# A change to a kernel

A Trainium2 kernel in Tile. Each change is traced through the code before it is run; then its result is given, and at the end why.

## The reference

~~~python
import math
import jax, jax.numpy as jnp
from jax import lax
import numpy as np
D_MODEL = 1024
BATCH = 1
SEQ = 1024
DEPTH = 1
HEAD_DIM = 64
DIL_GROUPS = ((128, 1), (512, 4), (2048, 16))
N_GROUPS = 3
HEADS_PER_GROUP = 4
N_ATTN_HEADS = N_GROUPS * HEADS_PER_GROUP
ATTN_W = N_ATTN_HEADS * HEAD_DIM
ATTN_OUT_W = HEADS_PER_GROUP * HEAD_DIM
BLK = 128
SGU_CHUNK = 128
SGU_GROUPS = 4
SGU_W = 512
SGU_GROUP_W = SGU_W // SGU_GROUPS
N_BRANCH = 2
IN_W = 3 * ATTN_W + 2 * SGU_W + N_BRANCH * D_MODEL
MEM_LEN = 256
MEM_HEADS = 4
MEM_HEAD_DIM = 128
MEM_W = MEM_HEADS * MEM_HEAD_DIM
D_FF = -(-8 * D_MODEL // (3 * 256)) * 256
EPS = 1e-6
kernel_name = "hybrid_dilated_attn_sgu_gated_block"
def rmsnorm(x, g):
    xf = x.astype(jnp.float32)
    r = lax.rsqrt(jnp.mean(xf * xf, axis=-1, keepdims=True) + EPS)
    return (xf * r * g.astype(jnp.float32)).astype(x.dtype)
def alibi_slopes_grouped():
    def pow2(n):
        start = 2.0 ** (-8.0 / n)
        return [start ** (i + 1) for i in range(n)]
    n = N_ATTN_HEADS
    if math.log2(n).is_integer():
        s = pow2(n)
    else:
        c = 2 ** int(math.floor(math.log2(n)))
        s = pow2(c) + pow2(2 * c)[0::2][: n - c]
    s = np.array(sorted(s, reverse=True), dtype=np.float32)
    return s.reshape(N_GROUPS, HEADS_PER_GROUP)
def dilated_causal_window_attention(q, k, v, slopes, window, dilation):
    B, S, H, Dh = q.shape
    n_back = window // dilation
    assert n_back <= BLK
    sub_len = -(-S // dilation)
    L = -(-sub_len // BLK) * BLK
    S_pad = L * dilation
    nb = L // BLK
    def to_blocks(t):
        t = jnp.pad(t, ((0, 0), (0, S_pad - S), (0, 0), (0, 0)))
        t = t.reshape(B, nb, BLK, dilation, H, Dh)
        return t.transpose(0, 3, 4, 1, 2, 5)
    def with_prev(t):
        prev = jnp.pad(t, ((0, 0), (0, 0), (0, 0), (1, 0), (0, 0), (0, 0)))[:, :, :, :-1]
        return jnp.concatenate([prev, t], axis=4)
    qb = to_blocks(q)
    kk = with_prev(to_blocks(k))
    vv = with_prev(to_blocks(v))
    s = jnp.einsum('brhnqd,brhnkd->brhnqk', qb, kk).astype(jnp.float32) * (Dh ** -0.5)
    steps = (np.arange(BLK)[:, None] + BLK) - np.arange(2 * BLK)[None, :]
    band = (steps >= 0) & (steps <= n_back)
    no_prev = (np.arange(nb)[:, None, None] == 0) & (np.arange(2 * BLK)[None, None, :] < BLK)
    valid = band[None] & ~no_prev
    dist = jnp.asarray((np.clip(steps, 0, None) * dilation).astype(np.float32))
    bias = -jnp.asarray(slopes)[:, None, None, None] * dist[None, None]
    s = jnp.where(jnp.asarray(valid), s + bias, -jnp.inf)
    mx = jnp.max(s, axis=-1, keepdims=True)
    e = jnp.exp(s - mx)
    den = jnp.sum(e, axis=-1, keepdims=True)
    o = jnp.einsum('brhnqk,brhnkd->brhnqd', e, vv.astype(jnp.float32)) / den
    lse = (mx + jnp.log(den))[..., 0]
    o = o.transpose(0, 3, 4, 1, 2, 5).reshape(B, S_pad, H, Dh)[:, :S]
    lse = lse.transpose(0, 3, 4, 1, 2).reshape(B, S_pad, H)[:, :S]
    return o, lse
def spatial_gating(uv, w_s, b_s, g):
    B, S, _ = uv.shape
    z = jax.nn.gelu(uv)
    u, v = jnp.split(z, 2, axis=-1)
    v = rmsnorm(v, g)
    v = v.reshape(B, S // SGU_CHUNK, SGU_CHUNK, SGU_GROUPS, SGU_GROUP_W)
    mixed = jnp.einsum('gts,bnsgc->bntgc', jnp.tril(w_s), v) + b_s.T[:, :, None]
    return u * mixed.reshape(B, S, SGU_W)
def memory_cross_attention(c, m, w_q, w_kv, w_o):
    B, S, _ = c.shape
    M = m.shape[1]
    q = (c @ w_q).reshape(B, S, MEM_HEADS, MEM_HEAD_DIM)
    kv = (m @ w_kv).reshape(B, M, 2, MEM_HEADS, MEM_HEAD_DIM)
    k, v = kv[:, :, 0], kv[:, :, 1]
    s = jnp.einsum('bshd,bmhd->bhsm', q, k).astype(jnp.float32) * (MEM_HEAD_DIM ** -0.5)
    p = jax.nn.softmax(s, axis=-1)
    o = jnp.einsum('bhsm,bmhd->bshd', p, v.astype(jnp.float32)).astype(c.dtype)
    return o.reshape(B, S, MEM_W) @ w_o
def setup_inputs(seed: int = 0) -> dict:
    key = jax.random.key(seed)
    ks = jax.random.split(key, 24)
    f32 = jnp.float32
    def nrm(k, shape, scale):
        return jax.random.normal(k, shape, f32) * scale
    def gain(k, shape):
        return 1.0 + 0.02 * jax.random.normal(k, shape, f32)
    L = DEPTH
    return {
        "x": nrm(ks[0], (BATCH, SEQ, D_MODEL), 1.0),
        "mem": nrm(ks[1], (BATCH, MEM_LEN, D_MODEL), 1.0),
        "g_mix": gain(ks[2], (L, D_MODEL)),
        "w_in": nrm(ks[3], (L, D_MODEL, IN_W), D_MODEL ** -0.5),
        "b_gate": nrm(ks[4], (L, N_BRANCH * D_MODEL), 0.1),
        "w_sgu_spatial": nrm(ks[5], (L, SGU_GROUPS, SGU_CHUNK, SGU_CHUNK), 0.5 * SGU_CHUNK ** -0.5),
        "b_sgu_spatial": 1.0 + nrm(ks[6], (L, SGU_GROUPS, SGU_CHUNK), 0.1),
        "g_sgu": gain(ks[7], (L, SGU_W)),
        "w_branch_attn": nrm(ks[8], (L, ATTN_OUT_W, D_MODEL), ATTN_OUT_W ** -0.5),
        "w_branch_sgu": nrm(ks[9], (L, SGU_W, D_MODEL), SGU_W ** -0.5),
        "w_out": nrm(ks[10], (L, D_MODEL, D_MODEL), D_MODEL ** -0.5),
        "g_cross": gain(ks[11], (L, D_MODEL)),
        "g_mem": gain(ks[12], (L, D_MODEL)),
        "w_q_cross": nrm(ks[13], (L, D_MODEL, MEM_W), D_MODEL ** -0.5),
        "w_kv_cross": nrm(ks[14], (L, D_MODEL, 2 * MEM_W), D_MODEL ** -0.5),
        "w_o_cross": nrm(ks[15], (L, MEM_W, D_MODEL), MEM_W ** -0.5),
        "g_ffn": gain(ks[16], (L, D_MODEL)),
        "w_gate_up": nrm(ks[17], (L, D_MODEL, 2 * D_FF), D_MODEL ** -0.5),
        "w_down": nrm(ks[18], (L, D_FF, D_MODEL), D_FF ** -0.5),
        "g_final": gain(ks[19], (D_MODEL,)),
    }
def reference(x, mem, g_mix, w_in, b_gate, w_sgu_spatial, b_sgu_spatial, g_sgu,
              w_branch_attn, w_branch_sgu, w_out, g_cross, g_mem, w_q_cross,
              w_kv_cross, w_o_cross, g_ffn, w_gate_up, w_down, g_final):
    B, S, D = x.shape
    slopes = alibi_slopes_grouped()
    h = x
    for l in range(DEPTH):
        a = rmsnorm(h, g_mix[l])
        proj = a @ w_in[l]
        q, k, v, uv, gl = jnp.split(
            proj, [ATTN_W, 2 * ATTN_W, 3 * ATTN_W, 3 * ATTN_W + 2 * SGU_W], axis=-1)
        q = q.reshape(B, S, N_GROUPS, HEADS_PER_GROUP, HEAD_DIM)
        k = k.reshape(B, S, N_GROUPS, HEADS_PER_GROUP, HEAD_DIM)
        v = v.reshape(B, S, N_GROUPS, HEADS_PER_GROUP, HEAD_DIM)
        outs, lses = [], []
        for gi, (win, dil) in enumerate(DIL_GROUPS):
            o, lse = dilated_causal_window_attention(
                q[:, :, gi], k[:, :, gi], v[:, :, gi], slopes[gi], win, dil)
            outs.append(o)
            lses.append(lse)
        outs = jnp.stack(outs)
        alpha = jax.nn.softmax(jnp.stack(lses), axis=0)
        y_attn = jnp.sum(alpha[..., None] * outs, axis=0).reshape(B, S, ATTN_OUT_W).astype(x.dtype)
        y_sgu = spatial_gating(uv, w_sgu_spatial[l], b_sgu_spatial[l], g_sgu[l])
        gates = jax.nn.sigmoid((gl + b_gate[l]).astype(jnp.float32)).astype(x.dtype)
        gates = gates.reshape(B, S, N_BRANCH, D)
        merged = (gates[:, :, 0] * (y_attn @ w_branch_attn[l])
                  + gates[:, :, 1] * (y_sgu @ w_branch_sgu[l]))
        h = h + merged @ w_out[l]
        c = rmsnorm(h, g_cross[l])
        m = rmsnorm(mem, g_mem[l])
        h = h + memory_cross_attention(c, m, w_q_cross[l], w_kv_cross[l], w_o_cross[l])
        f = rmsnorm(h, g_ffn[l])
        gt, up = jnp.split(f @ w_gate_up[l], 2, axis=-1)
        h = h + (jax.nn.silu(gt) * up) @ w_down[l]
    return rmsnorm(h, g_final)
_drawn_inputs = setup_inputs
def setup_inputs(seed=0):
    import zlib
    import numpy as np
    out = dict(_drawn_inputs(seed))
    spreads = {}
    factors = {'g_mix': 5.16,
     'b_gate': 3.449,
     'g_sgu': 8.0,
     'g_cross': 8.0,
     'g_mem': 8.0,
     'g_ffn': 11.137,
     'g_final': 8.031}
    for name, (base, spread) in spreads.items():
        noise = np.random.default_rng([zlib.crc32(name.encode()), seed]).standard_normal(out[name].shape)
        drawn = base * np.exp(spread * noise) if base else spread * noise
        out[name] = __import__('jax').numpy.asarray(drawn.astype(out[name].dtype))
    for name, factor in factors.items():
        out[name] = (out[name] * factor).astype(out[name].dtype)
    return out
~~~

## The kernel

This version passes the check below. Parts that the changes do not touch are left out, as marked.

~~~python
from contextlib import ExitStack
import concourse.bass as bass
import concourse.tile as tile
from concourse import mybir
from concourse.masks import make_identity
from concourse._compat import with_exitstack
F32 = mybir.dt.float32
F32R = mybir.dt.float32r
I32 = mybir.dt.int32
AF = mybir.ActivationFunctionType
ALU = mybir.AluOpType
PSUM = bass.MemoryType.PSUM
P = 128
D = 1024
S = 1024
NK = D // P
NT = S // P
HALF = 512
HD = 64
GROUPS = 3
HPG = 4
ATTN_W = 768
SGU_W = 512
MEM = 256
MH = 4
MEM_W = 512
FF = 2816
NJ = FF // P
EPS = 1e-6
MASKED = 1e30
class Order:
    def __init__(self, limit):
        self.now = 0.0
        self.limit = limit
        self.live = []
        self.waiting = []
    def spawn(self, gen, delay=0.0, key=None):
        self.waiting.append([self.now + delay, gen, key])
    def _advance(self, th):
        try:
            cost, lat = next(th[1])
            self.now += cost
            th[0] = self.now + lat
        except StopIteration:
            self.live.remove(th)
    def _chains(self):
        while True:
            while self.waiting and len(self.live) < self.limit:
                self.live.append(self.waiting.pop(0))
            for th in self.live:
                if th[0] <= self.now:
                    self._advance(th)
                    break
            else:
                return
    def run(self, main):
        for cost, _ in main:
            self.now += cost
            self._chains()
        self.join()
    def busy(self, key=None):
        return any(key is None or th[2] == key for th in self.live + self.waiting)
    def join(self, key=None):
        while self.busy(key):
            self._chains()
            if self.live:
                self.now = max(self.now, min(th[0] for th in self.live))
# ... lines 68 to 93 left out
):
    nc = tc.nc
    const = ctx.enter_context(tc.tile_pool(name="const", bufs=1))
    small = ctx.enter_context(tc.tile_pool(name="small", bufs=2))
    big = ctx.enter_context(tc.tile_pool(name="big", bufs=8))
    heap = ctx.enter_context(tc.tile_pool(name="heap", bufs=20))
    wst = ctx.enter_context(tc.tile_pool(name="wst", bufs=3))
    whl = ctx.enter_context(tc.tile_pool(name="whl", bufs=4))
    wk = ctx.enter_context(tc.tile_pool(name="wk", bufs=8))
    pp = ctx.enter_context(tc.tile_pool(name="pp", bufs=8, space=PSUM))
    dram = ctx.enter_context(tc.tile_pool(name="dram", bufs=1, space=bass.MemoryType.DRAM))
    def H(name, dt=F32, shape=(P, 1024)):
        return heap.tile(list(shape), dt, name=name, tag="h")
    def BIG(name, shape):
        return big.tile(list(shape), F32R, name=name, tag="b")
    def W(name, dt=F32, shape=(P, 512)):
        return wk.tile(list(shape), dt, name=name, tag="w")
    def PS(name="ps", shape=(P, 512)):
        return pp.tile(list(shape), F32, name=name, tag="p")
    def split(src, hi, lo, pin=False, eng=None):
        i = nc.scalar.activation(hi, src, AF.Copy)
        if pin:
            tc.keep_in_program_order(i)
        (eng or nc.vector).tensor_sub(lo, src, hi.bitcast(F32))
    def load(srcs):
        st = wst.tile([P, 1024], F32, name="wst", tag="st")
        n = 0
        for s in srcs:
            _, k, c = s.shape
            nc.sync.dma_start(st[:, n:n + k * c].rearrange("p (k c) -> p k c", c=c), s)
            n += k * c
        return st, n
    def load_split(srcs, shape, dst=None, eng=None):
        ld = load(srcs)
        yield
        st, n = ld
        if dst is None:
            wh = whl.tile([P, 1024], F32R, name="wh", tag="hi")
            wl = whl.tile([P, 1024], F32R, name="wl", tag="lo")
            dst = (wh, wl)
        split(st[:, :n], dst[0][:, :n], dst[1][:, :n], eng=eng)
        k, c = shape
        yield tuple(d[:, :n].rearrange("p (k c) -> p k c", c=c) for d in dst)
    def cols(w, c0, n, k0=0, k1=NK):
        return w[0, k0 * P:k1 * P, c0:c0 + n].rearrange("(k p) c -> p k c", p=P)
    def mm3(ps, terms, t):
        n = len(terms)
        for i, (lh, ll, rh, rl) in enumerate(terms):
            nc.tensor.matmul(ps, lhsT=lh, rhs=rh, start=(i == 0), stop=False)
            nc.tensor.matmul(ps, lhsT=lh, rhs=rl, start=False, stop=False)
            nc.tensor.matmul(ps, lhsT=ll, rhs=rh, start=False, stop=(i == n - 1))
            yield 3 * t, 0.0
    ident = const.tile([P, P], F32, name="ident")
    make_identity(nc, ident)
    def rsqrt(ss, n, count):
        t = [small.tile([P, 8], F32, name=f"rt{i}", tag=f"rt{i}")[:, :n] for i in range(3)]
        ms, y, q = t
        yi = small.tile([P, 8], I32, name="ryi", tag="ryi")[:, :n]
        nc.vector.tensor_scalar(ms, ss, 1.0 / count, EPS, op0=ALU.mult, op1=ALU.add)
        nc.vector.tensor_scalar(yi, ms.bitcast(I32), 1, None, op0=ALU.logical_shift_right)
        nc.vector.tensor_scalar(y.bitcast(I32), yi, -1, 0x5F3759DF, op0=ALU.mult, op1=ALU.add)
        for _ in range(3):
            nc.vector.tensor_mul(q, y, y)
            nc.vector.scalar_tensor_tensor(q, q, -0.5, ms, op0=ALU.mult, op1=ALU.mult)
            nc.vector.scalar_tensor_tensor(y, q, 1.5, y, op0=ALU.add, op1=ALU.mult)
        return y
    def neg_rsqrt(ss, n):
        ms = [small.tile([P, 2], F32, name=f"nm{i}", tag=f"nm{i}") for i in range(3)]
        yi = small.tile([P, 2], I32, name="nyi", tag="nyi")
        y = small.tile([P, 2], F32, name="ny", tag="ny", bufs=4)
        q = small.tile([P, 2], F32, name="nq", tag="nq")
# ... lines 165 to 177 left out
    def norm_rows(srcs, hn=None, pin=False):
        n = len(srcs)
        ss = small.tile([P, 8], F32, name="ss", tag="ss")
        hn = hn or [H("hn") for _ in srcs]
        for i, s in enumerate(srcs):
            a = nc.scalar.activation(hn[i], s, AF.Square, accum_out=ss[:, i:i + 1])
            if pin:
                tc.keep_in_program_order(a)
        r = neg_rsqrt(ss[:, :n], n)
        for i, s in enumerate(srcs):
            nc.vector.tensor_scalar(hn[i], s, r[:, i:i + 1], None, op0=ALU.mult)
        return hn
    def turn(hn, g, dst):
        for kk in range(4):
            ps = PS("psT")
            for k2 in range(2):
                for i in range(2):
                    k = 2 * kk + k2
                    nc.tensor.transpose(ps[:, k2 * 256 + i * P:k2 * 256 + (i + 1) * P],
                                        hn[i][:, k * P:(k + 1) * P], ident)
            hi, lo = dst(kk)
            for k2 in range(2):
                gc = colc[:, g + 2 * kk + k2:g + 2 * kk + k2 + 1]
                p = ps[:, k2 * 256:(k2 + 1) * 256]
                nc.scalar.activation(hi[:, k2], p, AF.Copy, scale=gc)
                nc.vector.scalar_tensor_tensor(lo[:, k2], p, gc, hi[:, k2].bitcast(F32),
                                               op0=ALU.mult, op1=ALU.subtract)
            yield 0.44, 0.3
    def norm_T(srcs, g, dst, lat=5.0, hn=None, pin=False):
        hn = norm_rows(srcs, hn, pin)
        yield 0.0, lat
        yield from turn(hn, g, dst)
    G_MIX, G_CROSS, G_MEM, G_FFN = 20, 28, 36, 44
    order = Order(4)
    T512, T256, T128 = 0.2135, 0.107, 0.107
    plan = []
    def plan_w(*items):
        plan.extend(items)
    ready_w = []
    def start_w():
        g = plan.pop(0)()
        next(g)
        return g
    def next_w(ahead=2):
        while plan and len(ready_w) < 1 + ahead:
            ready_w.append(next(start_w()))
        return ready_w.pop(0)
    def chunk(w, c0, eng=None):
        return lambda: load_split([cols(w, c0, P)], (NK, P), eng=eng)
    def chunk256(w, c0, i, eng=None):
        return lambda: load_split([cols(w, c0, 256, 4 * i, 4 * i + 4)], (4, 256), eng=eng)
    def rows(w, k):
        return lambda: load_split([w[0, k * P:(k + 1) * P, :][:, None, :]], (1, 1024))
    def qk_col(g, pr, which):
        return which * ATTN_W + (g * HPG + 2 * pr) * HD
    GATE0 = 3 * ATTN_W + 2 * SGU_W
    SGU0 = 3 * ATTN_W
    QK_PAIRS = [(g, pr) for g in range(GROUPS) for pr in range(2)]
    GATES = D // P
    for g in range(GROUPS):
        plan_w(*[chunk256(w_in, 2 * ATTN_W + g * 256, i, eng=nc.gpsimd if g < 2 else None) for i in range(2)])
    for ch in range(2):
        plan_w(*[chunk256(w_in, SGU0 + SGU_W + ch * 256, i) for i in range(2)])
    def plan_wino(w, *cs):
        plan_w(*[lambda c=c: wino_weights(w, *c) for c in cs])
    plan_wino(w_in, *[(qk_col(g, pr, 0), qk_col(g, pr, 1)) for g, pr in QK_PAIRS])
    plan_wino(w_in, *[(SGU0 + j * P, SGU0 + (j + 1) * P) for j in (0, 2)])
    plan_wino(w_in, *[(GATE0 + j * P, GATE0 + D + j * P) for j in range(GATES)])
    plan_w(*[chunk(w_kv_cross, h_ * P) for h_ in range(MH)])
    plan_w(*[chunk256(w_kv_cross, MEM_W + ch * 256, i) for ch in range(2) for i in range(2)])
    plan_w(*[chunk256(w_branch_sgu, jj * 256, 0) for jj in range(4)])
    plan_w(*[lambda q=q: load_split([cols(w_branch_attn, q * 512, 512, 0, 2)], (2, 512)) for q in range(2)])
    wo_big = []
    def wo_rows(k):
        def go():
            if k >= 4:
                return rows(w_out, k)()
            if k % 2 == 0:
                wo_big[:] = [BIG(f"wo{hl}{k}", (P, 2, 1024)) for hl in range(2)]
            return load_split([w_out[0, k * P:(k + 1) * P, :][:, None, :]], (1, 1024),
                              tuple(t[:, k % 2, :] for t in wo_big))
        return go
    plan_w(*[wo_rows(k) for k in range(NK)])
    plan_w(*[chunk(w_q_cross, h_ * P) for h_ in range(MH)])
    plan_w(*[rows(w_o_cross, k) for k in range(MH)])
    FF_GROUPS = [(j, j + 1) for j in range(0, NJ - 4, 2)] + [tuple(range(NJ - 4, NJ))]
    hm_d = dram.tile([NJ, P, S], F32, name="hm_d")
    h_d = dram.tile([NT, P, D], F32, name="h_d")
    def ff_hidden(j):
        def go():
            t = BIG("hm", (P, 2, S))
            return load_split([hm_d[j][:, None, :]], (1, S), (t[:, 0], t[:, 1]))
        return go
    plan_w(chunk(w_gate_up, 0), chunk(w_gate_up, FF))
    plan_wino(w_gate_up, *[(j * P, FF + j * P) for j in range(1, NJ)])
    for js in FF_GROUPS:
        for jj in js:
            plan_w(ff_hidden(jj), rows(w_down, jj))
    QUARTERS = (("A11", "A12"), ("A21", "A22"))
    fc, fc_big = {}, {}
    def operand(name, in_big):
        fc_big[name] = in_big
        if in_big:
            fc[name] = [BIG(f"{name}{hl}", (P, 4, HALF)) for hl in range(2)]
        else:
            fc[name] = [[H(f"{name}{hl}{kk}", F32R).rearrange("p (k t) -> p k t", k=2) for kk in range(2)]
                        for hl in range(2)]
    def fc_kk(name, hl, kk):
        return fc[name][hl][:, 2 * kk:2 * kk + 2] if fc_big[name] else fc[name][hl][kk]
    def fc_k(name, hl, k):
        return fc_kk(name, hl, k // 2)[:, k % 2]
    def a_k(half, hl, k):
        return fc_k(QUARTERS[half][k // 4], hl, k % 4)
    def sums(raw, last_big):
        for name in ("S1", "S2", "S3", "S4"):
            operand(name, name == last_big)
        late = []
        for kk in range(2):
            a11, a12, a21, a22 = [raw(n, kk) for n in ("A11", "A12", "A21", "A22")]
            def sp(src, name, eng=None, kk=kk):
                split(src, fc_kk(name, 0, kk), fc_kk(name, 1, kk), eng=eng)
            nc.vector.tensor_add(a22, a21, a22)
# ... lines 300 to 311 left out
    def wino_weights(w_all, c0, c1):
        G, _ = load([cols(w_all, c0, P)])
        U, _ = load([cols(w_all, c1, P)])
        yield
        w = {}
        def hl(src, hi, lo, names):
            split(src, hi, lo)
            for i, n in enumerate(names):
                w[n] = (hi[:, i * 512:(i + 1) * 512], lo[:, i * 512:(i + 1) * 512])
        def pair():
            return (whl.tile([P, 1024], F32R, name="wh", tag="hi"), whl.tile([P, 1024], F32R, name="wl", tag="lo"))
        hl(G, *pair(), ("B11", "B21"))
        t1 = H("t1", F32R)
        t1f = W("t1f")
        nc.vector.tensor_sub(t1f, U[:, :512], G[:, :512])
        nc.vector.tensor_sub(U[:, :512], U[:, 512:], U[:, :512])
        nc.vector.tensor_sub(G[:, :512], U[:, 512:], t1f)
        nc.vector.tensor_sub(G[:, 512:], G[:, 512:], G[:, :512])
        split(t1f, t1[:, :512], t1[:, 512:])
        w["T1"] = (t1[:, :512], t1[:, 512:])
        hl(G, H("t2h", F32R), H("t2l", F32R), ("T2", "T4"))
        hl(U, *pair(), ("T3", "B22"))
        yield w
    def prod(ps, w, b, a, first):
        for k in range(4):
            ks = slice(k * P, (k + 1) * P)
            wh, wl = w[b][0][:, ks], w[b][1][:, ks]
            ah, al = fc_k(a, 0, k), fc_k(a, 1, k)
            for i, (l, r) in enumerate(((wh, ah), (wh, al), (wl, ah))):
                nc.tensor.matmul(ps, lhsT=l, rhs=r, start=first and k == 0 and i == 0, stop=k == 3 and i == 2,
                                 skip_group_check=not first)
            yield 3 * T512, 0.0
    def wino(out):
        w = next_w(1)
        a = PS("psg")
        yield from prod(a, w, "B11", "A11", True)
        p1 = W("p1")
        nc.scalar.activation(p1, a, AF.Copy)
        b, c = PS("psb"), PS("psc")
        yield from prod(b, w, "T2", "S2", True)
        u = W("u2")
        nc.vector.tensor_add(u, p1, b)
        yield from prod(c, w, "T1", "S1", True)
        v = W("v")
        nc.vector.tensor_add(v, p1, c)
        yield from prod(a, w, "B21", "A12", False)
        out.c11(a)
        yield from prod(b, w, "T3", "S3", False)
        out.c22(v, b)
        yield from prod(c, w, "B22", "S4", False)
        out.c12(u, c)
        yield from prod(b, w, "T4", "A22", False)
        out.c21(p1, b)
    for q in QUARTERS[0] + QUARTERS[1]:
        operand(q, True)
    def featT(ps, w, t0, n):
        half, t = divmod(t0, HALF)
        return mm3(ps, [(w[0][:, k], w[1][:, k], a_k(half, 0, k)[:, t:t + n], a_k(half, 1, k)[:, t:t + n])
                        for k in range(NK)], T512 if n == 512 else T256)
    def x_sums():
        def raw(name, kk):
            t = H("raw")
            nc.gpsimd.tensor_add(t, fc_kk(name, 0, kk).bitcast(F32).rearrange("p k t -> p (k t)"),
                                 fc_kk(name, 1, kk).bitcast(F32).rearrange("p k t -> p (k t)"))
            return t.rearrange("p (k t) -> p k t", k=2)
        sums(raw, "S4")
    DIL = (1, 4, 8)
    bias, consts_ = [], {}
    colc = const.tile([P, 52], F32, name="colc")
    nmx = const.tile([P, 96], F32, name="nmx")
    den = const.tile([P, 96], F32, name="den")
    def qk_view(g, t, t0, n):
        d = DIL[g]
        return t.rearrange("p (r i) -> p i r", r=d)[:, t0 // d:(t0 + n) // d, :]
    def by_dil(g, t):
        return t.rearrange("p (i r) -> p i r", r=DIL[g])
    QSCALE = -(HD ** -0.5)
    def token_major(w, tb, ps):
        half, t = divmod(tb, 4)
        ts = slice(t * P, (t + 1) * P)
        return mm3(ps, [(a_k(half, 0, k)[:, ts], a_k(half, 1, k)[:, ts], w[k // 4][0][:, k % 4], w[k // 4][1][:, k % 4])
                        for k in range(NK)], T256)
    qk_d = dram.tile([GROUPS, 2, 2, P, S], F32, name="qk_d")
    v_d = dram.tile([GROUPS, S, 256], F32, name="v_d")
    u_d = dram.tile([4, P, S], F32, name="u_d")
    sv_d = dram.tile([NT, P, SGU_W], F32, name="sv_d")
    sig_d = dram.tile([2, GATES, P, S], F32, name="sig_d")
    ROWS = ((b_gate[0], 16), (g_sgu[0], 4), (g_mix[0], 8), (g_cross[0], 8), (g_mem[0], 8), (g_ffn[0], 8))
    def load_rows(rows_, q):
        rowc = W("rowc")
        r = 0
        for src, n in rows_:
            q.dma_start(rowc[r:r + n, :P], src.rearrange("(a p) -> a p", p=P))
            r += n
        return rowc
    def turn_rows(rowc, n, pos, neg):
        pc = PS("psc")
        nc.tensor.transpose(pc[:, :n], rowc[:n, :P], ident[:n, :n])
        nc.vector.tensor_copy(colc[:, pos], pc[:, pos])
        nc.vector.tensor_scalar(colc[:, neg], pc[:, neg], -1.0, None, op0=ALU.mult)
    def load_bias():
        two = big.tile([P, 2, 1024], F32, name="bias", tag="b")
        nc.gpsimd.dma_start(two, bias_tab[:, :2048].rearrange("p (g c) -> p g c", g=2))
        one = H("bias2", shape=(P, 512))
        nc.gpsimd.dma_start(one, bias_tab[:, 2048:2560])
        bias.extend([two[:, 0], two[:, 1], one])
    def start():
        xs = [H("xin") for _ in range(NT)]
        def load_x(*bs):
            for b in bs:
                nc.sync.dma_start(xs[b], x[0, b * P:(b + 1) * P, :])
        def norm_x(b):
            hn = H("hn")
            ss = small.tile([P, 8], F32, name="ss", tag="ss")
            nc.scalar.activation(hn, xs[b], AF.Square, accum_out=ss[:, 0:1])
            r = neg_rsqrt(ss[:, 0:1], 1)
            def scale():
                for n in range(2):
                    ns = slice(n * 512, (n + 1) * 512)
                    nc.vector.scalar_tensor_tensor(hn[:, ns], xs[b][:, ns], r[:, 0:1], gb[n],
                                                   op0=ALU.mult, op1=ALU.mult)
                return hn
            return scale
        def turn_x(hn, b):
            half, t = divmod(b, 4)
            for q in range(2):
                ps = PS("psT")
                for k in range(4):
                    nc.tensor.transpose(ps[:, k * P:(k + 1) * P], hn[:, (4 * q + k) * P:(4 * q + k + 1) * P], ident)
                hi, lo = [fc[QUARTERS[half][q]][hl][:, :, t * P:(t + 1) * P] for hl in range(2)]
                split(ps.rearrange("p (k t) -> p k t", k=4), hi, lo)
        def first(b, ps):
            for n, (al, wl) in enumerate(((0, 0), (1, 0), (0, 1))):
                for k in range(NK):
                    nc.tensor.matmul(ps, lhsT=a_k(0, al, k)[:, b * P:(b + 1) * P], rhs=ws[k // 4][wl][:, k % 4],
                                     start=n == 0 and k == 0, stop=n == 2 and k == NK - 1)
        def warm(n):
            ps = PS("warm")
            for _ in range(n):
                nc.tensor.transpose(ps[:, :P], ident, ident)
        with tc.manual_schedule():
# ... lines 453 to 461 left out
            nc.vector.memset(minus[:1, :P], -1.0)
            gb = [PS("gb") for _ in range(2)]
            warm(18)
            for n in range(2):
                nc.tensor.matmul(gb[n], lhsT=minus[:1, :P], rhs=grow[n][:1, :], start=True, stop=True)
            warm(10)
            hn = {0: norm_x(0)()}
# ... lines 469 to 477 left out
            for b in range(0, NT, 2):
                for c in range(4):
                    g, i = divmod(c, 2)
                    if b and b + 2 < NT and c < 2:
                        hn[b + 2 + i] = norm_x(b + 2 + i)()
                    if i == 0:
                        ps = PS("psv")
                    pi = ps[:, i * 256:(i + 1) * 256]
                    if b == 0 and g == 0:
                        first(i, pi)
                        if i == 0:
                            turn_x(hn.pop(1), 1)
                            hn[2] = norm_x(2)()
                            ws.append(next(w[3]))
                        else:
                            hn[3] = norm_x(3)()
                    else:
                        yield from token_major(ws[2 * g:2 * g + 2], b + i, pi)
                    if b + 2 < NT and c >= 2:
                        turn_x(hn.pop(b + 2 + i), b + 2 + i)
                    if i == 1:
                        o = vs[g][b // 4][:, (b % 4) * 256:(b % 4 + 2) * 256]
                        if g == 0:
                            nc.scalar.activation(o, ps, AF.Copy)
                        else:
                            nc.vector.tensor_copy(o, ps)
        turn_rows(load_rows(ROWS, nc.gpsimd), 52, slice(0, 20), slice(28, 52))
        for g in range(2):
            for b4 in range(2):
                store_v(g, b4, vs[g][b4])
    qk, vts, oT = {}, {}, {}
    def store_v(g, b4, t):
        nc.sync.dma_start(v_d[g, b4 * 512:(b4 + 1) * 512].rearrange("(b i) c -> i b c", i=P),
                          t.rearrange("p (b c) -> p b c", c=256))
    def proj_v(g):
        w = [next_w(), next_w()]
        for b4 in range(2):
            t = H("v")
            for b2 in range(2):
                ps = PS("psv")
                for i in range(2):
                    yield from token_major(w, 4 * b4 + 2 * b2 + i, ps[:, i * 256:(i + 1) * 256])
                nc.scalar.activation(t[:, b2 * 512:(b2 + 1) * 512], ps, AF.Copy)
            store_v(g, b4, t)
    class QK:
        def __init__(self, g, pr):
            self.g, self.pr = g, pr
            self.t = [H("q"), H("k")]
        def add(self, which, half, x_, y_):
            g = self.g
            nc.vector.tensor_add(qk_view(g, self.t[which], half * HALF, HALF), by_dil(g, x_), by_dil(g, y_))
        def q(self, half, src):
            g = self.g
            nc.scalar.activation(qk_view(g, self.t[0], half * HALF, HALF), by_dil(g, src), AF.Copy, scale=QSCALE)
        def store(self, which):
            nc.sync.dma_start(qk_d[self.g, self.pr, which], self.t[which])
        def c11(self, a):
            self.q(0, a)
        def c22(self, v, b):
            self.add(1, 1, v, b)
        def c12(self, u, c):
            self.add(1, 0, u, c)
            self.store(1)
        def c21(self, p1, b):
            nc.vector.tensor_add(p1, p1, b)
            self.q(1, p1)
            self.store(0)
    class Act:
        def __init__(self, func, dst, bias_=(None, None)):
            self.func, self.dst, self.bias = func, dst, bias_
            self.t = [H("act") for _ in range(2)]
        def put(self, which, half, src):
            kw = {} if self.bias[which] is None else {"bias": self.bias[which]}
            nc.scalar.activation(self.t[which][:, half * HALF:(half + 1) * HALF], src, self.func, **kw)
        def add(self, which, half, x_, y_):
            nc.vector.tensor_add(x_, x_, y_)
            self.put(which, half, x_)
        def c11(self, a):
            self.put(0, 0, a)
        def c22(self, v, b):
            self.add(1, 1, v, b)
        def c12(self, u, c):
            self.add(1, 0, u, c)
            nc.scalar.dma_start(self.dst[1], self.t[1])
        def c21(self, p1, b):
            self.add(0, 1, p1, b)
            nc.scalar.dma_start(self.dst[0], self.t[0])
    def gate_bias(which, j):
        return colc[:, which * 8 + j:which * 8 + j + 1]
# ... lines 567 to 583 left out
    def units(g):
        if g == 0:
            return [[(0, (0,))]] + [[(b, (b - 1, b))] for b in range(1, 8)]
        if g == 1:
            its = []
            for r in (0, 2):
                its.append([(2 * r, (2 * r,)), (2 * r + 2, (2 * r + 2,))])
                its.append([(2 * r + 1, (2 * r, 2 * r + 1))])
                its.append([(2 * r + 3, (2 * r + 2, 2 * r + 3))])
            return its
        return [[(b, (b,)), (b + 1, (b + 1,))] for b in range(0, 8, 2)]
    def attn_it(g, pr, it, st):
# ... lines 596 to 599 left out
        T = W("T")
# ... lines 601 to 614 left out
        for (b, kbs, hh, c0, n, S_ps) in lay:
# ... lines 616 to 624 left out
        for j in range(c // P):
            nc.tensor.transpose(E_ps[:, j * P:(j + 1) * P], T[:, j * P:(j + 1) * P], ident)
        ET = W("ET")
        st["n"] += 1
        if st["n"] % 2:
            nc.scalar.activation(ET[:, :c], E_ps[:, :c], AF.Copy)
        else:
            nc.vector.tensor_copy(ET[:, :c], E_ps[:, :c])
        yield c / P * 0.107, 1.4
        for (b, kbs, hh, c0, n, _) in sorted(lay, key=lambda l: l[0]):
            q4, ob = divmod(b, 4)
            if q4 not in st:
                st[q4] = [PS("psO"), 0]
            O = st[q4][0]
            for j, kb in enumerate(kbs):
                v = vt[kb // 4][:, (kb % 4) * 256 + (2 * pr + hh) * HD:(kb % 4) * 256 + (2 * pr + hh + 1) * HD]
                nc.tensor.matmul(O[hh * HD:(hh + 1) * HD, ob * P:(ob + 1) * P], lhsT=v,
                                 rhs=ET[:, c0 + j * P:c0 + (j + 1) * P],
                                 start=(j == 0), stop=(j == len(kbs) - 1))
            st[q4][1] += 1
            if st[q4][1] == 8:
# ... lines 646 to 648 left out
                if d == 1:
                    o = o[:, :, q4 * 512:(q4 + 1) * 512]
                else:
                    o = o[:, q4 * nr:(q4 + 1) * nr, :]
                nc.scalar.activation(o, O.rearrange("p (r i) -> p r i", r=nr), AF.Copy)
        yield c / P * 0.2, 0.0
    def spawn_attn():
        its = [(g, pr) for g in range(GROUPS) for pr in range(2)]
        def add(i):
            if i < len(its):
                load_qk(*its[i])
            yield 0.0, 0.0
        for i, (g, pr) in enumerate(its):
            st = {"n": 0}
            for n, it in enumerate(units(g)):
                order.spawn(attn_it(g, pr, it, st), delay=1.5, key="attn%d" % g)
                if n == 4:
                    order.spawn(add(i + 2), key="load")
            if pr == 1:
                order.spawn(stats(g), key="stats")
        order.spawn(combine(), key="combine")
    vt_s = []
    def sv(tb, c0=0, n=512):
        return vt_s[tb // 4][:, tb % 4, c0:c0 + n]
    ssv = const.tile([P, 16], F32, name="ssv")
    rsv = const.tile([P, 8], F32, name="rsv")
    def proj_sv(ch):
        w = [next_w(), next_w()]
        for b4 in range(2):
            t = H("sv")
            for b2 in range(2):
                ps = PS("psv")
                for i in range(2):
                    yield from token_major(w, 4 * b4 + 2 * b2 + i, ps[:, i * 256:(i + 1) * 256])
                nc.scalar.activation(t[:, b2 * 512:(b2 + 1) * 512], ps, AF.Gelu_apprx_tanh)
                junk = W("junk")
                for i in range(2):
                    tb = 4 * b4 + 2 * b2 + i
                    nc.scalar.activation(junk[:, i * 256:(i + 1) * 256],
                                         t[:, (2 * b2 + i) * 256:(2 * b2 + i + 1) * 256], AF.Square,
                                         accum_out=ssv[:, ch * 8 + tb:ch * 8 + tb + 1])
            nc.sync.dma_start(sv_d[4 * b4:4 * b4 + 4, :, ch * 256:(ch + 1) * 256].rearrange("b i c -> i b c"),
                              t.rearrange("p (b c) -> p b c", c=256))
        if ch == 1:
            nc.vector.tensor_add(ssv[:, :8], ssv[:, :8], ssv[:, 8:])
            nc.vector.tensor_copy(rsv, rsqrt(ssv[:, :8], 8, SGU_W))
    def sgu_start():
        ws_f = W("wsf")
        nc.sync.dma_start(ws_f.rearrange("p (g s) -> p g s", g=4), w_sgu_spatial[0].rearrange("g t s -> t g s"))
        for g in range(4):
            nc.gpsimd.affine_select(ws_f[:, g * P:(g + 1) * P], ws_f[:, g * P:(g + 1) * P], pattern=[[-1, P]],
                                    compare_op=ALU.is_ge, fill=0.0, base=0, channel_multiplier=1)
        sguc = H("sguc")
        consts_["sguc"] = sguc
        nc.sync.dma_start(sguc[:, 512:1024], bass.AP(tensor=b_sgu_spatial.tensor, offset=b_sgu_spatial.offset,
                                                     ap=[[0, P], [1, 512]]))
        yield 0.0, 4.0
        ps = PS("pst")
        for g in range(4):
            nc.tensor.transpose(ps[:, g * P:(g + 1) * P], ws_f[:, g * P:(g + 1) * P], ident)
        nc.vector.tensor_copy(sguc[:, :512], ps)
        yield 0.43, 0.0
    def sgu_load():
        for half in range(2):
            nc.gpsimd.dma_start(vt_s[half], sv_d[4 * half:4 * half + 4].rearrange("b i c -> i b c"))
    def sgu_norm():
        for tb in range(NT):
            nc.vector.tensor_scalar(sv(tb), sv(tb), rsv[:, tb:tb + 1], None, op0=ALU.mult)
    yS, yA = [], []
    def spatial():
        sguc = consts_["sguc"]
        for g in range(4):
# ... lines 721 to 724 left out
            for half in range(2):
                ps = PS("psm")
                for i in range(4):
                    tb = half * 4 + i
                    nc.tensor.matmul(ps[:, i * P:(i + 1) * P], lhsT=sv(tb, g * P, P),
                                     rhs=sguc[:, g * P:(g + 1) * P], start=True, stop=True)
                m = W("m")
                bsb = sguc[:, 512 + g * P:512 + (g + 1) * P][:, None, :].to_broadcast([P, 4, P])
                nc.vector.scalar_tensor_tensor(m.rearrange("p (a t) -> p a t", a=4),
                                               ps.rearrange("p (a t) -> p a t", a=4), colc[:, 16 + g:17 + g], bsb,
                                               op0=ALU.mult, op1=ALU.add)
                hs = slice(half * HALF, (half + 1) * HALF)
                nc.vector.tensor_mul(m, m, ut[:, hs])
                split(m, yh[:, hs], yl[:, hs])
                yield 0.86, 0.0
            yS.append((yh, yl))
    sc_d = dram.tile([GROUPS, 2, HPG, S], F32, name="sc_d")
    wt_d = dram.tile([GROUPS, HPG, S], F32, name="wt_d")
    def comb(i):
        return consts_["comb"][:64, i * 64:(i + 1) * 64]
# ... lines 745 to 749 left out
        ps = PS("pst")
# ... lines 751 to 797 left out
    def branch_sgu(jj):
        wb = next_w(1)
        t = big.tile([P, 2, 1024], F32, name="mg", tag="b")
# ... lines 801 to 803 left out
        for half in range(2):
# ... lines 805 to 815 left out
        for half in range(2):
# ... lines 817 to 831 left out
    def mem_norm():
        mt = [H("mem") for _ in range(2)]
        junk = H("junk")
        ss = small.tile([P, 8], F32, name="ss", tag="ss")
# ... lines 836 to 871 left out
    def half_tiles(dst, half, name):
        dst[half] = [[BIG(f"{name}{half}{hl}{kq}", (P, 4, HALF)) for kq in range(2)] for hl in range(2)]
    def norm_half(dst, half, i, g, name):
        if i == 0:
            half_tiles(dst, half, name)
        tb = half * 4 + 2 * i
        yield from norm_T(h[tb:tb + 2], g, lambda kk: tuple(
            dst[half][hl][kk // 2][:, 2 * (kk % 2):2 * (kk % 2) + 2, i * 256:(i + 1) * 256] for hl in range(2)),
            pin=half == 0)
    def f_rhs(f, hl, k):
        return f[hl][k // 4][:, k % 4]
    def out_proj():
# ... lines 884 to 900 left out
        for tb in range(NT):
# ... lines 902 to 917 left out
    def q_proj(half):
        order.join("c%d" % half)
        if half == 0:
            wqs.extend(next_w(0) for _ in range(MH))
        qT[half] = [[H("qTh", F32R), H("qTl", F32R)] for _ in range(2)]
        for hh in range(MH):
            ps = PS("psq")
            c = cT[half]
            yield from mm3(ps, [(wqs[hh][0][:, k], wqs[hh][1][:, k], f_rhs(c, 0, k), f_rhs(c, 1, k))
                                for k in range(NK)], T512)
            split(ps, *[t[:, (hh % 2) * 512:(hh % 2 + 1) * 512] for t in qT[half][hh // 2]])
    sc = float(P) ** -0.5
    oc = {}
    def cross_it(half, hp, t4, st):
        kT, vm = mem_["kT"], mem_["vm"]
        ps = PS("pss")
# ... lines 934 to 939 left out
        mx = small.tile([P, 8], F32, name="cmx", tag="cmx", bufs=4)
# ... lines 941 to 943 left out
        E = W("cE")
# ... lines 945 to 976 left out
    def spawn_cross(half):
        for hp in range(2):
            st = {}
            for t4 in range(4):
                order.spawn(cross_it(half, hp, t4, st), delay=1.5, key="x%d" % half)
# ... lines 982 to 1008 left out
    def norm_ff(half, i):
        src = h[half * 4 + 2 * i:half * 4 + 2 * i + 2]
        ss = small.tile([P, 8], F32, name="ss", tag="ss")
# ... lines 1012 to 1044 left out
        for half in range(2):
# ... lines 1046 to 1058 left out
    class Hidden:
        def __init__(self, j):
            self.j = j
            self.t = H("hmf")
        def c11(self, a):
            nc.scalar.activation(self.t[:, :HALF], a, AF.Silu)
        def c22(self, v, b):
            self.up = v
            nc.vector.tensor_add(v, v, b)
        def c12(self, u, c):
            nc.vector.tensor_add(u, u, c)
            nc.vector.tensor_mul(self.t[:, :HALF], self.t[:, :HALF], u)
        def c21(self, p1, b):
            t = self.t[:, HALF:]
            nc.vector.tensor_add(p1, p1, b)
            nc.scalar.activation(t, p1, AF.Silu)
            nc.vector.tensor_mul(t, t, self.up)
            nc.sync.dma_start(hm_d[self.j], self.t)
    def down(js, final=False):
        if final:
            ng = H("ng")
            ap = bass.AP(tensor=g_final.tensor, offset=g_final.offset, ap=[[0, P], [1, D]])
            tc.keep_in_program_order(nc.scalar.dma_start(ng, ap))
            nc.gpsimd.tensor_scalar(ng, ng, -1.0, None, op0=ALU.mult)
        if js[0] == 0:
            for tb in range(NT):
                h[tb] = H("h")
                nc.sync.dma_start(h[tb], h_d[tb])
        wd = []
        for jj in js:
            hm[jj] = next_w(2)
            wd.append(next_w(2))
        for tb in range(NT):
            ts = slice(tb * P, (tb + 1) * P)
            if final:
                y = H("y")
                ss = small.tile([P, 8], F32, name="ss", tag="ss")
            last = final and tb == NT - 1
            pieces = ((0, 512), (512, 256), (768, 256)) if last else ((0, 512), (512, 512))
            for i, (c0, n) in enumerate(pieces):
                ns = slice(c0, c0 + n)
                ps = PS("psd")[:, :n]
                yield from mm3(ps, [(hm[j][0][:, 0, ts], hm[j][1][:, 0, ts], w[0][:, 0, ns], w[1][:, 0, ns])
                                    for j, w in zip(js, wd)], n / 512 * T512)
                nc.vector.tensor_add(h[tb][:, ns], h[tb][:, ns], ps)
                if final:
                    nc.scalar.activation(y[:, ns], h[tb][:, ns], AF.Square, accum_out=ss[:, i:i + 1])
            if not final:
                continue
            nc.vector.tensor_add(ss[:, 4:5], ss[:, 0:1], ss[:, 1:2])
            if last:
                nc.vector.tensor_add(ss[:, 4:5], ss[:, 4:5], ss[:, 2:3])
            r = neg_rsqrt(ss[:, 4:5], 1)
            for n in range(2):
                ns = slice(n * 512, (n + 1) * 512)
                if last:
                    nc.vector.scalar_tensor_tensor(y[:, ns], h[tb][:, ns], r[:, 0:1], ng[:, ns],
                                                   op0=ALU.mult, op1=ALU.mult)
                    nc.sync.dma_start(out[0, tb * P:(tb + 1) * P, ns], y[:, ns])
                else:
                    nc.scalar.activation(y[:, ns], h[tb][:, ns], AF.Copy, scale=r[:, 0:1])
                    nc.gpsimd.tensor_mul(y[:, ns], y[:, ns], ng[:, ns])
            if not last:
                nc.sync.dma_start(out[0, tb * P:(tb + 1) * P, :], y)
    def main():
        yield from start()
        x_sums()
        yield from proj_v(2)
        for ch in range(2):
            yield from proj_sv(ch)
        for g, pr in QK_PAIRS:
            yield from wino(QK(g, pr))
        for j in (0, 2):
            yield from wino(Act(AF.Gelu_apprx_tanh, (u_d[j], u_d[j + 1])))
        for j in range(GATES):
            if j == GATES - 1:
                order.spawn(mem_norm(), key="mem")
            yield from wino(Act(AF.Sigmoid, (sig_d[0, j], sig_d[1, j]), (gate_bias(0, j), gate_bias(1, j))))
        vt_s.extend(big.tile([P, 4, SGU_W], F32, name="sv", tag="b") for _ in range(2))
        with tc.manual_schedule():
            load_qk(0, 0)
            load_bias()
            yield from mem_kv(0)
            sgu_load()
            yield from mem_kv(1)
            load_qk(0, 1)
            order.spawn(sgu_start(), key="sgu")
            yield from mem_kv(2)
            spawn_attn()
            yield from mem_kv(3)
        sgu_norm()
# ... lines 1150 to 1176 left out
    def pow2(n):
        start = 2.0 ** (-8.0 / n)
        return [start ** (i + 1) for i in range(n)]
# ... lines 1180 to 1196 left out
_INS = ["x", "mem", "g_mix", "w_in", "b_gate", "w_sgu_spatial", "b_sgu_spatial", "g_sgu", "w_branch_attn",
        "w_branch_sgu", "w_out", "g_cross", "g_mem", "w_q_cross", "w_kv_cross", "w_o_cross", "g_ffn",
        "w_gate_up", "w_down", "g_final"]
_OUTS = [((1, S, D), "float32")]
def kernel(**inputs):
# ... lines 1202 to 1209 left out
    for name in _INS + list(consts):
        a = _np.ascontiguousarray(inputs[name] if name in inputs else consts[name])
        arrays[f"in_{name}_dram"] = a
        args.append(nc.dram_tensor(f"in_{name}_dram", a.shape, _mybir.dt.from_np(a.dtype), kind="ExternalInput").ap())
    for i, (shape, dtype) in enumerate(_OUTS):
        dt = _mybir.dt.from_np(_np.dtype(dtype))
        args.append(nc.dram_tensor(f"out_{i}_dram", shape, dt, kind="ExternalOutput").ap())
# ... lines 1217 to 1221 left out
~~~

## The check

Each version is built for the chip and then run in the instruction-level simulator with its race detector on. The run must end, and the outputs must be finite and agree with the reference within bounds. A version can fail by a data race, a semaphore race, a deadlock, NaN or inf, wrong values, a read of memory that it has not written, or a refusal by the build. The simulator fills memory that was never written with NaN and refuses most reads of bytes that still belong to an earlier tile. Tile gives a tile its slot at its first write; tiles of one tag take their slots in the order in which the code first writes them, while other ready work may be reordered; a deadlock over slots is found when the kernel is built. The race detector takes semaphore waits and drains, with what follows from them, as order. Queue order serves between TensorE's matmuls and transposes, except in the row-tile case below; on another engine it does not order a compute instruction's write after an earlier compute instruction's read, whatever the distance. It also counts as data races, when nothing orders them, two engines on one PSUM bank and 32-partition quadrant, reads included; two matmuls from different row tiles of one tiling mode into one bank and quadrant; and two Pool instructions in which different Q7 cores both read or both write the same 16 partitions, the cores being counted from each operand's start partition. A wait on an engine's compute instruction covers its earlier compute instructions. Most reads of SBUF or PSUM bytes last written under another tensor's name are refused, padding included.

## Change 1, to the kernel above

~~~diff
--- before.py
+++ after.py
@@ -236,8 +236,7 @@
     GATES = D // P
     for g in range(GROUPS):
         plan_w(*[chunk256(w_in, 2 * ATTN_W + g * 256, i, eng=nc.gpsimd if g < 2 else None) for i in range(2)])
-    for ch in range(2):
-        plan_w(*[chunk256(w_in, SGU0 + SGU_W + ch * 256, i) for i in range(2)])
+    plan_w(lambda: rows_weights(w_in, SGU0 + SGU_W))
     def plan_wino(w, *cs):
         plan_w(*[lambda c=c: wino_weights(w, *c) for c in cs])
     plan_wino(w_in, *[(qk_col(g, pr, 0), qk_col(g, pr, 1)) for g, pr in QK_PAIRS])
@@ -361,6 +360,69 @@
         yield from prod(c, w, "B22", "S4", False)
         out.c12(u, c)
         yield from prod(b, w, "T4", "A22", False)
+        out.c21(p1, b)
+    def rows_weights(w_all, c0):
+        def part(k0, c):
+            return load([cols(w_all, c, 256, k0, k0 + 4)])[0]
+        G0, U0, U1 = part(0, c0), part(0, c0 + 256), part(4, c0 + 256)
+        yield
+        w = {}
+        def hl(src, name, heap_):
+            if heap_:
+                w[name] = (H("rwh", F32R), H("rwl", F32R))
+            else:
+                w[name] = (whl.tile([P, 1024], F32R, name="wh", tag="hi"),
+                           whl.tile([P, 1024], F32R, name="wl", tag="lo"))
+            split(src, *w[name])
+        hl(G0, "B11", False)
+        nc.vector.tensor_sub(G0, U0, G0)
+        hl(U1, "B22", False)
+        nc.vector.tensor_sub(U0, U1, U0)
+        nc.vector.tensor_sub(U1, U1, G0)
+        hl(U1, "T2", True)
+        hl(G0, "T1", True)
+        G1 = part(4, c0)
+        hl(G1, "B21", False)
+        nc.vector.tensor_sub(G1, G1, U1)
+        hl(U0, "T3", True)
+        hl(G1, "T4", False)
+        yield w
+    def prod_rows(ps, w, b, a, first):
+        for t in range(4):
+            p = ps[t // 2][:, (t % 2) * 256:(t % 2 + 1) * 256]
+            for k in range(4):
+                wh, wl = [x_[:, k * 256:(k + 1) * 256] for x_ in w[b]]
+                ah, al = [fc_k(a, hl, k)[:, t * P:(t + 1) * P] for hl in range(2)]
+                for i, (l, r) in enumerate(((ah, wh), (ah, wl), (al, wh))):
+                    nc.tensor.matmul(p, lhsT=l, rhs=r, start=first and k == 0 and i == 0, stop=k == 3 and i == 2,
+                                     skip_group_check=not first)
+                yield 3 * T256, 0.0
+    def wino_rows(out):
+        w = next_w(0)
+        def two(make, name):
+            return [make(name) for _ in range(2)]
+        def plus(d, x_, y_):
+            for i in range(2):
+                nc.vector.tensor_add(d[i], x_[i], y_[i])
+        a = two(PS, "psg")
+        yield from prod_rows(a, w, "B11", "A11", True)
+        p1 = two(W, "p1")
+        for i in range(2):
+            nc.scalar.activation(p1[i], a[i], AF.Copy)
+        b, c = two(PS, "psb"), two(PS, "psc")
+        yield from prod_rows(b, w, "T2", "S2", True)
+        u = two(W, "u2")
+        plus(u, p1, b)
+        yield from prod_rows(c, w, "T1", "S1", True)
+        v = two(W, "v")
+        plus(v, p1, c)
+        yield from prod_rows(a, w, "B21", "A12", False)
+        out.c11(a)
+        yield from prod_rows(b, w, "T3", "S3", False)
+        out.c22(v, b)
+        yield from prod_rows(c, w, "B22", "S4", False)
+        out.c12(u, c)
+        yield from prod_rows(b, w, "T4", "A22", False)
         out.c21(p1, b)
     for q in QUARTERS[0] + QUARTERS[1]:
         operand(q, True)
@@ -510,7 +572,7 @@
         nc.sync.dma_start(v_d[g, b4 * 512:(b4 + 1) * 512].rearrange("(b i) c -> i b c", i=P),
                           t.rearrange("p (b c) -> p b c", c=256))
     def proj_v(g):
-        w = [next_w(), next_w()]
+        w = [next_w(0), next_w(0)]
         for b4 in range(2):
             t = H("v")
             for b2 in range(2):
@@ -672,24 +734,30 @@
         return vt_s[tb // 4][:, tb % 4, c0:c0 + n]
     ssv = const.tile([P, 16], F32, name="ssv")
     rsv = const.tile([P, 8], F32, name="rsv")
-    def proj_sv(ch):
-        w = [next_w(), next_w()]
-        for b4 in range(2):
+    class SV:
+        def put(self, ch, half, src):
             t = H("sv")
             for b2 in range(2):
-                ps = PS("psv")
+                o = t[:, b2 * 512:(b2 + 1) * 512]
+                nc.scalar.activation(o, src[b2], AF.Gelu_apprx_tanh)
                 for i in range(2):
-                    yield from token_major(w, 4 * b4 + 2 * b2 + i, ps[:, i * 256:(i + 1) * 256])
-                nc.scalar.activation(t[:, b2 * 512:(b2 + 1) * 512], ps, AF.Gelu_apprx_tanh)
-                junk = W("junk")
-                for i in range(2):
-                    tb = 4 * b4 + 2 * b2 + i
-                    nc.scalar.activation(junk[:, i * 256:(i + 1) * 256],
-                                         t[:, (2 * b2 + i) * 256:(2 * b2 + i + 1) * 256], AF.Square,
+                    tb = 4 * half + 2 * b2 + i
+                    nc.scalar.activation(src[b2][:, i * 256:(i + 1) * 256], o[:, i * 256:(i + 1) * 256], AF.Square,
                                          accum_out=ssv[:, ch * 8 + tb:ch * 8 + tb + 1])
-            nc.sync.dma_start(sv_d[4 * b4:4 * b4 + 4, :, ch * 256:(ch + 1) * 256].rearrange("b i c -> i b c"),
+            nc.scalar.dma_start(sv_d[4 * half:4 * half + 4, :, ch * 256:(ch + 1) * 256].rearrange("b i c -> i b c"),
                               t.rearrange("p (b c) -> p b c", c=256))
-        if ch == 1:
+        def add(self, ch, half, x_, y_):
+            for a, b in zip(x_, y_):
+                nc.vector.tensor_add(a, a, b)
+            self.put(ch, half, x_)
+        def c11(self, a):
+            self.put(0, 0, a)
+        def c22(self, v, b):
+            self.add(1, 1, v, b)
+        def c12(self, u, c):
+            self.add(1, 0, u, c)
+        def c21(self, p1, b):
+            self.add(0, 1, p1, b)
             nc.vector.tensor_add(ssv[:, :8], ssv[:, :8], ssv[:, 8:])
             nc.vector.tensor_copy(rsv, rsqrt(ssv[:, :8], 8, SGU_W))
     def sgu_start():
@@ -1124,8 +1192,7 @@
         yield from start()
         x_sums()
         yield from proj_v(2)
-        for ch in range(2):
-            yield from proj_sv(ch)
+        yield from wino_rows(SV())
         for g, pr in QK_PAIRS:
             yield from wino(QK(g, pr))
         for j in (0, 2):
~~~

### Trace

1. The hunks, in order.
 - The plan replaces four `chunk256` v-gating loads with one `rows_weights(w_in, SGU0 + SGU_W)` item.
 - New `rows_weights` uses tags `st` (3 slots), `hi`/`lo` (4 each) and `h` (20).
 - New `prod_rows` writes lists of two PSUM tiles, each used as two 256-column halves.
 - New `wino_rows` uses six `p` tiles and six `w` tiles.
 - `proj_v` calls `next_w(0)` instead of `next_w()`.
 - `proj_sv` becomes class `SV`, which writes `sv` heap tiles, `ssv`, `sv_d` and, as a scratch output, `src`.
 - `main` calls `wino_rows(SV())`.

2. Weight order in the plan. After the six v chunks comes one `rows_weights` item, then the `wino_weights` items. `proj_v(2)` takes two items with `next_w(0)`, then `wino_rows` takes one with `next_w(0)`. Lines of `start` that consume the first items are left out. The printed `ws` and `w[3]` use is consistent with four items taken there, and nothing more is claimed.

3. Staging slots: can `G1 = part(4, c0)` deadlock, as it is a fourth `st` tile in a pool of 3? G0, U0 and U1 hold the three. G0's last access is the split in `hl(G0, "T1", True)`, which is emitted before `part(4, c0)`. The first write of G1 can wait for G0's release, and that release depends only on earlier instructions. U1 is still read by `tensor_sub(G1, G1, U1)` and U0 by `hl(U0, "T3", True)`, both in other slots. No cycle arises.

4. `hi`/`lo` slots. B11, B22, B21 and T4 make four pairs, equal to `bufs=4`. The earlier holders are the weights of `proj_v(2)` and weights taken before them, whose matmuls are all emitted before `next_w(0)` in `wino_rows` runs. The next `next_w(1)` comes only after `wino_rows` has emitted all its products, so each wait points backwards.

5. Heap. S1 to S3 take 4 tiles each, 12 in all, and S4 is in `big`. T1, T2 and T3 add 6, giving 18. One or two `sv` tiles bring it to 20 at most, and an older `sv` tile is released by its DMA, already emitted. `w` holds p1, u and v at two tiles each, 6 of 8. `p` holds a, b and c at two banks each, 6 of 8.

6. Weight algebra. G0=B11, U0=B12, U1=B22, G1=B21.
 - G0 becomes B12-B11=T1, after the B11 split has read it.
 - U0 becomes B22-B12=T3.
 - U1 becomes B22-T1=T2, after the B22 split.
 - G1 becomes B21-T2=T4, after the B21 split.
 `wino_weights` forms the same four: `t1f`, `U[:, :512]`, `G[:, :512]`, `G[:, 512:]`. Layout: `part` gives `[128, 4, 256]`, and `x_[:, k * 256:(k + 1) * 256]` picks row block k. The shapes agree.

7. Operand legality. `lhsT=ah` is `[128, 128]` F32R and `rhs=wh` is `[128, 256]`; the output is 256 fp32 columns in one bank. In `SV.put`, ScalarE reads PSUM `src[b2]` and later writes its Square results there in fp32, a 4-byte write to PSUM, which the engine is allowed. `o` has already been read out by then, and `a` is not read again after `c11`. Output mapping `put(0,0)`, `(1,1)`, `(1,0)`, `(0,1)` equals that of `Act`.

8. `ssv` columns `ch * 8 + tb`: `c11` fills 0-3, `c22` 12-15, `c12` 8-11, `c21` 4-7. All sixteen are written before the `tensor_add` in `c21`. Nothing is unwritten there.

9. PSUM accumulation, the first pass. Call `prod_rows(a, w, "B11", "A11", True)`. Flags: `start=first and k == 0 and i == 0`, once per t.
 - t=0: `p = a[0][:, 0:256]`. The first matmul has start; twelve matmuls finish the B11·A11 sum, bits set in columns 0-255.
 - t=1: `p = a[0][:, 256:512]`, the same bank. Its first matmul again has start=True.
 - t=2 and t=3: the same in `a[1]`.
 What does the second start do to columns 0-255? The Trainium skill's PSUM page states that a first-in-group matmul clears the written bits of the whole 2 KiB bank over the quadrants it writes, leaving the data. M=128 covers all four quadrants. So after t=1, columns 0-255 keep their data with bits clear, while 256-511 have bits set.

10. Does that matter at once? `nc.scalar.activation(p1[i], a[i], AF.Copy)` reads data, which is intact, so p1 is right. `token_major` also places two groups in one bank, but each group is finished before the next starts and nothing accumulates afterwards, so the clearing is harmless there.

11. The second pass into the same tiles: `prod_rows(a, w, "B21", "A12", False)`. Here `first` is False, so no matmul has start.
 - t=0, k=0, i=0 writes `a[0][:, 0:256]` with bits clear. The same page says a matmul without the flag overwrites where the bit is clear. The B11·A11 sum in those columns is replaced by the first B21·A12 term, and the other eleven matmuls add to that.
 - t=1 writes columns 256-511 with bits set: it accumulates properly.
 - t=2 loses its sum in `a[1][:, 0:256]`; t=3 is right.
 So `out.c11(a)` receives only A12·B21 for token blocks 0 and 2.

12. The other tiles. `b`: T2·S2 with start, then T3·S3 without. Blocks t=0 and t=2 lose T2·S2, so `c22` gets v plus T3·S3 alone there, and `c21` lacks it also. By the final T4 pass the bits are all set, so that pass adds properly but to a wrong base. `c`: T1·S1 then B22·S4, with the same loss in `c12`. `wino` avoids this because `ps` there is one 512-column group with one start per bank.

13. Does anything stop the run earlier? `skip_group_check=not first` turns off the group check for the passes without start, and in the first passes each group stops before the next starts. All reads land on written bytes, and the values stay finite. TensorE order between matmuls serves, and Tile orders PE against ScalarE and VectorE on one tile.

14. Size of the effect. Half of the token blocks of all gating values v lose a whole partial product, of the same order as the value itself. They pass through gelu, the norm statistics and `spatial`, which mixes tokens within each 128-chunk, into the output. This exceeds any rounding bound.

15. Weighing. The slot, space and legality suspicions close. The one certain fault on every schedule is the second start in each bank, which clears the bits of its finished neighbour and makes the later accumulation overwrite. The forecast is finite but wrong values.

Verdict before the run: it gives wrong values (chance of passing: 4 in 100).

### Result

The version gave wrong values.

~~~text
output 0 (1, 1024, 1024): relative error 8.597e-01 (under 2e-2 is asked for); farthest at (0, 293, 24): -21.290006637573242 for 28.5986328125
~~~

## Trying a fix

Steps 9, 11 and 12 found this: in `prod_rows` each odd t's start clears its bank neighbour's bits. Output 0's relative error 8.597e-01 is the lost partial products; the farthest element, token 293, lies in block 2 (tokens 256-383), one of the losing blocks.

~~~diff
--- before.py
+++ after.py
@@ -395,6 +395,6 @@
                 ah, al = [fc_k(a, hl, k)[:, t * P:(t + 1) * P] for hl in range(2)]
                 for i, (l, r) in enumerate(((ah, wh), (ah, wl), (al, wh))):
-                    nc.tensor.matmul(p, lhsT=l, rhs=r, start=first and k == 0 and i == 0, stop=k == 3 and i == 2,
-                                     skip_group_check=not first)
+                    nc.tensor.matmul(p, lhsT=l, rhs=r, start=first and t % 2 == 0 and k == 0 and i == 0,
+                                     stop=k == 3 and i == 2, skip_group_check=not first or t % 2 == 1)
                 yield 3 * T256, 0.0
     def wino_rows(out):
~~~

The even t's start clears the whole bank once; the odd t's first matmul then meets clear bits and overwrites, and later passes add in both halves. Tile counts stay the same. The odd blocks now lack a start by design, so they carry the flag that the later passes already use. Queue order must keep t=0 ahead of t=1. The remaining risk is a second fault in `SV` or the weights. Chance of passing: 88 in 100.

The patched version passed the check.

The run confirms that one start per bank, on the even block, gives values within the bounds; the patched version was not run on a chip. The changed start cures the fault and keeps the seven-product scheme. The added `t % 2 == 1` in `skip_group_check` turns the group check off for the odd blocks' first pass; no run tried the new start without it, so its need is not proven.

## Why change 1 failed

The rule that decides the case is on the Trainium skill's PSUM page: a starting matmul clears the written bits, not the data, of the whole 2 KiB bank on every quadrant it writes, and a matmul without start overwrites where a bit is clear. A chip would be harmed too: the page describes this loss as measured on trn2, with no error raised. Before the change, `wino` had one 512-column group per bank, and two-group banks such as those of `proj_v` were never accumulated into afterwards.

The trace in hindsight. The forecast was right, and by the real cause. Step 9 decided it by counting the starts per bank, and step 11 followed the cleared bits into the overwriting pass. Recounted: four starts in two banks per first pass, eighteen heap tiles plus at most two, four `hi`/`lo` pairs, and the algebra of `T1` to `T4` all hold. Two clauses are wrong. Step 6 says that `part` gives `[128, 4, 256]`: that is the shape of the source that `cols` returns, while `part` returns the flat `[P, 1024]` staging tile, which is why the slices `x_[:, k * 256:(k + 1) * 256]` pick row block k, so its conclusion stands. Step 7 says that `o` has already been read out when the Square results are written, but it is `src[b2]` that has been read, into `o`; `o` is read by the Square itself and then by the store to `sv_d`. The conclusion of step 7, that overwriting `src[b2]` is harmless, stands. Step 2 rested partly on the left-out lines of `start`. The result settles that no slot deadlock, build refusal or unwritten read came first, as steps 3 to 5, 7, 8 and 13 argued; the patched version keeps those lines apart from the changed matmul call, so they stand there too.

To carry over. When a product that accumulates in several passes is split into column groups sharing a PSUM bank and quadrant, count the starts per bank: a second start clears the neighbour's bits, whether or not its group has finished, and a later matmul into it without start overwrites it.
